# A change to a kernel

A Trainium2 kernel in raw Bass. Each change is traced through the code before it is run; then its result is given, and at the end why.

## The inputs

From the reference program:

~~~python
D_MODEL = 1024
BATCH = 1
SEQ = 512
DEPTH = 2
N_EVEN = (DEPTH + 1) // 2
N_ODD = DEPTH // 2
NORM_EPS = 1e-6
RG_WIDTH = D_MODEL
RG_HEADS = 8
RG_HEAD_DIM = RG_WIDTH // RG_HEADS
RG_CONV = 4
RG_C = 8.0
RG_CONV_LEFT = 2
SC_WIDTH = D_MODEL
SC_CONV = 3
SC_CONV_LEFT = 1
EVEN_IN = 2 * RG_WIDTH + 4 * SC_WIDTH
EVEN_MIX = RG_WIDTH + SC_WIDTH
GLA_HEADS = 4
GLA_KEY = D_MODEL // 2
GLA_VAL = D_MODEL
GLA_DK = GLA_KEY // GLA_HEADS
GLA_DV = GLA_VAL // GLA_HEADS
GLA_RANK = 16
GLA_NORMALIZER = 16.0
GLA_CHUNK = 64
ODD_IN = 2 * GLA_KEY + 2 * GLA_VAL + 2 * GLA_RANK
N_A_LAYERS = DEPTH // 2
N_B_LAYERS = DEPTH - N_A_LAYERS
HEAD_DIM = 64
SB_HEADS = D_MODEL // HEAD_DIM
NSA_HEADS = D_MODEL // HEAD_DIM
NSA_KV_HEADS = 4
NSA_GROUP = NSA_HEADS // NSA_KV_HEADS
N_BRANCHES = 3
ROPE_DIMS = HEAD_DIM // 4
ROPE_THETA = 500000.0
D_FF = -(-8 * D_MODEL // (3 * 256)) * 256
Q_BLOCK = 128
SEL_Q_BLOCK = 64
CMP_BLOCK = 32
CMP_STRIDE = 16
CMP_HIDDEN = 4 * HEAD_DIM
SEL_BLOCK = 64
def setup_inputs(seed=0):
    out = dict(first_inputs(seed))
    for name, value in second_inputs(seed + 1).items():
        if name != "x":
            out[name + "_2"] = value
    return out
def setup_inputs(seed=0):
    import zlib
    import numpy as np
    out = dict(_drawn_inputs(seed))
    spreads = {}
    factors = {'rg_gate_b': 8.0,
     'ffn1_norm_2': 8.0,
     'mix_norm_2': 6.218,
     'ffn2_norm_2': 8.0,
     'kv_norm_2': 8.0,
     'nsa_k_norm_2': 8.0,
     'cmp_pos_k_2': 8.0,
     'cmp_pos_v_2': 36.208,
     'nsa_q_norm_2': 8.0}
    for name, (base, spread) in spreads.items():
        noise = np.random.default_rng([zlib.crc32(name.encode()), seed]).standard_normal(out[name].shape)
        drawn = base * np.exp(spread * noise) if base else spread * noise
        out[name] = __import__('jax').numpy.asarray(drawn.astype(out[name].dtype))
    for name, factor in factors.items():
        out[name] = (out[name] * factor).astype(out[name].dtype)
    return out
~~~

## The kernel

This version passes the check below. Parts that the changes do not touch are left out, as marked.

~~~python
from contextlib import ExitStack
import numpy as np
import concourse.bass as bass
from concourse import mybir
F32 = mybir.dt.float32
BF16 = mybir.dt.bfloat16
F32R = mybir.dt.float32r
U32 = mybir.dt.uint32
ACT = mybir.ActivationFunctionType
ALU = mybir.AluOpType
AX = mybir.AxisListType.X
P = 128
# ... lines 13 to 18 left out
GLA_HEADS, GLA_DK, GLA_DV, GLA_RANK, GLA_CHUNK = 4, 128, 256, 16, 64
# ... lines 20 to 27 left out
RING = 4
HALVES = (12, 10)
SLOT = HALVES[0] * P
LOG_SET = "natural_log_exp_and_others"
SB_LATE = [6, 14, 15, 7]
def ffn_stream(which, layer):
    return [(f"{which}_{way}_{layer}_{half}", 2 * n if way == "in" else DT, (DT if way == "in" else n) * P)
            for half, n in enumerate(HALVES) for way in ("in", "out")]
STREAM = [
    ("even_in", 48, 8 * P), ("even_out", 16, 8 * P),
    ("odd_v", 4, 8 * P), ("odd_r", 8, 8 * P), ("odd_v2", 4, 8 * P), ("odd_qk", 8, 8 * P), ("odd_out", 8, 8 * P),
    *ffn_stream("ffn1", 0),
    ("sb_qk", 12, 8 * P), ("sb_v", 8, 8 * P), ("sb_late", 4, 8 * P), ("sb_out", 8, 8 * P),
    *ffn_stream("ffn2", 0),
    ("kv_c", 4, 8 * P), ("kv_kv", 8, 8 * P), ("cmp_w1", 8, 8 * P),
    *ffn_stream("ffn1", 1),
    ("nsa_q", 8, 8 * P), ("nsa_out", 8, 8 * P),
    *ffn_stream("ffn2", 1),
# ... lines 46 to 65 left out
const_landed consts_landed out_stored slots_used split_begun w_ready w_cast
# ... lines 67 to 71 left out
updates_done states_done o_done o_scaled o_turned o_wide mix_first
gate_scaled silu_done hidden_wide hidden_high hidden_ready
sb_copies sb_values z_done log_done sp_high sp_ready sums_ready later_done w_done pv_done sb_stored
c_moved xb_ready k_squares k_sums k_roots k_roped k_turned k_low k_high cmp_done cmp_silu cmp_turned cmp_copied cmp_out
kc_squares kc_sums kc_root kc_roped kc_turned
gates_mm gates_copied gates_turned gates_taken q_rotated q_copied q_cosines q_shifted norms_mm norms_read norm_scale norm_root
z2_done max_ready probs_ready coef_ready scaled turned low_half high_half attended mix_high mix_low
""".split()
ODD_OUT = ([(m, k) for k in range(6) for m in (0, 1)] + [(m, k) for m in (2, 3, 4) for k in range(6)]
           + [(m, k) for m in range(5) for k in (6, 7)] + [(m, k) for m in (5, 6, 7) for k in range(8)])
ODD_BANK = [6, 7, 0, 1, 2, 4, 5, 6]
EARLY = 5
EVEN_K = list(range(DT, 2 * DT - 1)) + list(range(DT - 1)) + [2 * DT - 1, DT - 1]
EVEN_OUT = ([(m, k) for m in range(EARLY) for k in EVEN_K[:-2]] + [(m, k) for m in range(EARLY) for k in EVEN_K[-2:]]
            + [(m, k) for m in range(EARLY, DT) for k in EVEN_K])
EVEN_BANK = [0, 1, 2, 4, 5, 6, 7, 0]
def build(nc, x_in, consts_in, gates_in, weights, out):
    ctx = ExitStack()
    with ctx:
        sem = {}
        for name in SIGNALS:
            sem[name] = ctx.enter_context(nc.semaphore(name))
        landed = [ctx.enter_context(nc.semaphore(f"slot_landed_{j}")) for j in range(RING)]
        x_landed = [ctx.enter_context(nc.semaphore(f"x_landed_{k}")) for k in range(DT)]
        gate_landed = [ctx.enter_context(nc.semaphore(f"gate_landed_{j}")) for j in range(2)]
        base = (nc.sbuf_base + 31) // 32 * 32
        place = {}
        end = [0]
        def put(name, cols):
            place[name] = end[0]
            end[0] += cols
        def at(name, cols, start, dt=F32):
            return nc.alloc_sbuf_tensor_at(name, [P, cols], dt, offset=base + 4 * start)
        def tiled(name, n, cols, start, dt=F32):
            return at(name, n * cols, start, dt)[:, :].rearrange("p (k t) -> p k t", t=cols)
        FREE = 19840
        ARENA = FREE + DT * T + 4 * SLOT
        for name, cols in (("consts", (N_CONSTS + 7) // 8 * 8), ("small", 16), ("masks", 2 * P), ("res", DT * T),
                           ("hi", DT * T), ("ring", RING * SLOT), ("root", T), ("rinv", T), ("acc", T), ("arena", ARENA)):
            put(name, cols)
        ARENA_AT = place["arena"]
        LO_AT = ARENA_AT + FREE
        W_AT = LO_AT + DT * T
        res = tiled("res", DT, T, place["res"])
        hi = tiled("hi", DT, T, place["hi"], F32R)
        lo = tiled("lo", DT, T, LO_AT, F32R)
# ... lines 118 to 124 stand in the diff
        small = at("small", 16, place["small"])
        troot, rtok, rtok2 = (small[:, n * TT:(n + 1) * TT] for n in range(3))
        arena = at("arena", ARENA, ARENA_AT)
        masks = at("masks", 4 * P, place["masks"], BF16)
        ident_1, causal_1, sb_neg_1 = (masks[:, n * P:(n + 1) * P] for n in range(3))
        neg_c_1 = masks[:, 3 * P:3 * P + TT * N_CMP]
        ps = ctx.enter_context(nc.psum_tensor("ps", [P, 8, 512], F32))
        def con(name):
            at, n = CONST_AT[name]
            return consts[:, at:at + n]
        ident, ones = con("ident"), con("ones")
        eps = con("eps")
        class Region:
            def __init__(self, start=0, limit=ARENA):
                self.at = start
                self.limit = limit
            def take(self, cols):
                a = self.at
                self.at += cols
                assert self.at <= self.limit, (self.at, self.limit)
                return arena[:, a:a + cols]
            def tiles(self, k, n=T):
                return self.take(k * n).rearrange("p (k t) -> p k t", t=n)
        first = {}
        n0 = 0
        for name, slots, cols in STREAM:
            first[name] = n0
            n0 += slots
        slots_of = {name: slots for name, slots, _ in STREAM}
        cols_of = {name: cols for name, _, cols in STREAM}
        def used(name, n):
            return n + (first[name] + 2)
        def ready(name, n):
            return n + (first[name] + RING)
        FINISH = ["odd_pre", "ffn1_0", "mix_0", "ffn2_0", "kv", "ffn1_1", "mix_1", "ffn2_1"]
        STATS = ["even_pre", "even_post", "odd_pre", "odd_post", "ffn1_0", "mix_0", "ffn2_0", "kv", "mix_1", "ffn2_1"]
        ROWS = [s for s in STATS if s != "mix_1"]
        TOKENS = ["odd_pre", "mix_0", "kv", "mix_1"]
        RES = {}
        n0 = 0
        for name, tiles in (("even_out", DT), ("odd_out", DT), ("ffn1_0", 2 * DT), ("sb_out", DT), ("ffn2_0", 2 * DT),
                            ("ffn1_1", 2 * DT), ("nsa_out", DT), ("ffn2_1", 2 * DT)):
            RES[name] = n0
            n0 += tiles
        def update_of(step, d):
            odd = (step + d) % 2
# ... lines 171 to 193 left out
        def low_x_dve(dve, f, t):
            dve.wait_ge(sem["x_high"], DT * FINISH.index(f) + t + 1)
            nc.vector.scalar_tensor_tensor(lo[:, t, :], res[:, t, :], con("g_" + f)[:, t:t + 1],
                                           hi[:, t, :].bitcast(F32), ALU.mult, ALU.subtract).then_inc(sem["x_low"], 1)
# ... lines 198 to 209 left out
        def sums_pe(pe, s):
            pe.wait_ge(sem["square_added"], DT * STATS.index(s) + DT)
            if s in TOKENS:
                for t in range(TT):
                    mm = nc.tensor.matmul(ps[:, TOKEN_BANK, 2 * t:2 * t + 2], acc[:, t * P:(t + 1) * P], ones[:, 0:2],
                                          start=True, stop=True)
                mm.then_inc(sem["token_sums"], 1)
            if s in ROWS:
                nc.tensor.matmul(ps[:, SUM_BANK, :], ones, acc[:, :], start=True, stop=True).then_inc(sem["sumsq_ready"], 1)
        def post_sums_pe(pe, s, last):
            if last:
                pe.wait_ge(sem["square_ready"], DT * STATS.index(s) + DT)
                nc.tensor.matmul(ps[:, SUM_BANK, :], ones, root[:, :], start=False, stop=True).then_inc(sem["sumsq_ready"], 1)
            else:
                pe.wait_ge(sem["square_added"], DT * STATS.index(s) + DT - 1)
                pe.wait_ge(sem["y_moved"], DT * (s == "odd_post") + DT - 1)
                nc.tensor.matmul(ps[:, SUM_BANK, :], ones, acc[:, :], start=True, stop=False)
        def rinv_act(act, s):
            if not s.endswith("post"):
                act.preload_act_table_set(LOG_SET)
            if s in TOKENS:
                act.wait_ge(sem["token_sums"], TOKENS.index(s) + 1)
                nc.scalar.activation(troot, ps[:, TOKEN_BANK, 0:2 * TT:2], ACT.Ln, bias=eps, scale=1.0 / D)\
                    .then_inc(sem["token_root"], 1)
            if s in ROWS:
                act.wait_ge(sem["sumsq_ready"], ROWS.index(s) + 1)
                nc.scalar.activation(root[:, :], ps[:, SUM_BANK, :], ACT.Ln, bias=eps, scale=1.0 / D)\
                    .then_inc(sem["root_ready"], 1)
            act.drain()
            if s in ROWS:
                nc.scalar.activation(rinv[:, :], root[:, :], ACT.Exp, scale=-0.5).then_inc(sem["rinv_ready"], 1)
            if s in TOKENS:
                nc.scalar.activation(rtok, troot, ACT.Exp, scale=-0.5).then_inc(sem["token_rinv"], 1)
        def rinv_dve(dve, s):
            if s in TOKENS:
                dve.wait_ge(sem["token_rinv"], TOKENS.index(s) + 1)
            if s in ROWS:
                dve.wait_ge(sem["rinv_ready"], ROWS.index(s) + 1)
        def sums_read(pe, s):
            pe.wait_ge(sem["token_root"], TOKENS.index(s) + 1)
            if s in ROWS:
                pe.wait_ge(sem["root_ready"], ROWS.index(s) + 1)
        def split_slot(pool, name, i, j):
            cols = cols_of[name]
            high, low = (out_hi, out_lo) if name == "odd_out" else (w_hi, w_lo)
            pool.wait_ge(landed[j], 16 * i + 16 * (first[name] // RING + 1))
# ... lines 256 to 262 stand in the diff
            nc.gpsimd.tensor_tensor(low[:, j % 2, 0:cols], ring[:, j, 0:cols], high[:, j % 2, 0:cols].bitcast(F32),
                                    ALU.subtract).then_inc(sem["w_ready"], 1)
        def split_pool(pool, *names):
            for name in names:
                with pool.Fori(0, slots_of[name] // RING) as i:
                    for j in range(RING):
                        split_slot(pool, name, i, j)
        def split_first(pool, name):
            for j in range(2):
                split_slot(pool, name, 0, j)
            for j in (2, 3):
                pool.wait_ge(landed[j], 16 * (first[name] // RING + 1))
                pool.wait_ge(sem["slots_used"], first[name] + j + 1)
                nc.gpsimd.tensor_copy(w_hi[:, j % 2, 0:cols_of[name]], ring[:, j, 0:cols_of[name]]).then_inc(sem["w_cast"], 1)
            pool.wait_ge(sem["w_ready"], ready(name, RING))
            if slots_of[name] > RING:
                with pool.Fori(0, slots_of[name] // RING - 1) as i:
                    for j in range(RING):
                        split_slot(pool, name, i + 1, j)
        def product(bank, j, kt, x_hi, x_lo, wait_tile=None, first_k=0, last_k=None):
            for k in range(first_k, kt if last_k is None else last_k):
                if wait_tile is not None:
                    wait_tile(k)
                w = slice(k * P, (k + 1) * P)
                nc.tensor.matmul(bank, w_hi[:, j % 2, w], x_hi[:, k, :], start=(k == 0), stop=False)
                nc.tensor.matmul(bank, w_hi[:, j % 2, w], x_lo[:, k, :], start=False, stop=False)
                mm = nc.tensor.matmul(bank, w_lo[:, j % 2, w], x_hi[:, k, :], start=False, stop=(k == kt - 1))
            if last_k is None:
                mm.then_inc(sem["slots_used"], 1)
        def token_product(pe, name, g, bank, halves=None, between={}):
            for j in range(RING):
                pe.wait_ge(sem["w_ready"], ready(name, RING * g + j + 1))
                for k2 in range(2):
                    k = 2 * j + k2
                    w = slice(k2 * 512, (k2 + 1) * 512)
                    if halves is not None:
                        halves[0](k)
                    for t in range(TT):
                        tok = slice(t * P, (t + 1) * P)
                        o = ps[:, bank + t, :]
                        nc.tensor.matmul(o, hi[:, k, tok], w_hi[:, j % 2, w], start=(k == 0), stop=False)
                        nc.tensor.matmul(o, hi[:, k, tok], w_lo[:, j % 2, w], start=False, stop=False)
                    if halves is not None:
                        halves[1](k)
                    for t in range(TT):
                        tok = slice(t * P, (t + 1) * P)
                        mm = nc.tensor.matmul(ps[:, bank + t, :], lo[:, k, tok], w_hi[:, j % 2, w], start=False,
# ... lines 310 to 313 left out
        def out_pe(pe, name, x_hi, x_lo, lows, free, banks=(4, 5, 6, 7)):
            def low_ready(k):
                return pe.wait_ge(sem["mix_low"], lows + k + 1)
            pe.wait_ge(sem["w_ready"], ready(name, 1))
            product(ps[:, banks[0], :], 0, DT, x_hi, x_lo, low_ready, last_k=DT - 1)
            pe.wait_ge(sem["w_ready"], ready(name, 2))
# ... lines 320 to 322 left out
            for m in range(2, DT):
                if m >= RING:
                    pe.wait_ge(sem[free[0]], free[1] + m - RING + 1)
                pe.wait_ge(sem["w_ready"], ready(name, m + 1))
# ... lines 327 to 329 left out
        ytmp = tiled("ytmp", DT, T, ARENA_AT + 16 * T)
        y_lo = tiled("y_lo", 16, T, ARENA_AT, F32R)
# ... lines 332 to 335 left out
        cv = ring[:, 0, 8 * P:SLOT]
        rg = [ring[:, 1 + d, 8 * P:SLOT] for d in range(2)]
        tg = [w_tails[:, d, 8 * P:SLOT] for d in range(2)]
        hg = [w_tails[:, 2 + d, 8 * P:SLOT] for d in range(2)]
        ig, ag = (r.tiles(2) for _ in range(2))
# ... lines 341 to 357 left out
        gq_3 = [r.tiles(2) for _ in (1, 2, 0)]
# ... lines 359 to 368 left out
        out_hi = tiled("out_hi", 2, 4 * T, ARENA_AT + OUT_AT, F32R)
        out_lo = tiled("out_lo", 2, 4 * T, ARENA_AT + OUT_AT + 2 * T, F32R)
        r = Region(FREE + DT * T)
        qk_cols = cols_of["odd_qk"]
        kstn = [r.tiles(2)]
        places = [r.take(GLA_DV)]
        r.at = FREE + DT * T + SLOT
        places_behind = [r.take(GLA_DV) for n in range(qk_cols // GLA_DV)]
        places += [r.take(GLA_DV) for n in range((3 * SLOT - SLOT - qk_cols) // GLA_DV)]
        r.at = FREE + DT * T + 3 * SLOT
# ... lines 379 to 399 left out
        hid_hi = tiled("hid_hi", HALVES[0], T, ARENA_AT + r.at, F32R)
        hid_lo = tiled("hid_lo", HALVES[0], T, ARENA_AT + r.at + HALVES[0] * T, F32R)
# ... lines 402 to 406 left out
        SB_COLS = [384, 384, 512]
# ... lines 408 to 410 left out
        mix_hi_s = tiled("mix_hi_s", DT, T, ARENA_AT, F32R)
        mix_lo_s = tiled("mix_lo_s", DT, T, ARENA_AT + DT * T, F32R)
        r.at = (r.at + 7) // 8 * 8
        sp_hi, sp_lo, lg_first = [], [], []
        for part in (sp_hi, sp_lo):
            for n, cols in enumerate((384, 384, 384, 512)):
                part.append(tiled(f"sp_{'hi' if part is sp_hi else 'lo'}_{n}", 2, cols, ARENA_AT + r.at, F32R))
                place_of = r.take(2 * cols).rearrange("p (e n) -> p e n", e=2)
# ... lines 419 to 423 left out
        lg, wb = (r.take(4 * T).rearrange("p (b e n) -> p b e n", b=2, e=2) for _ in range(2))
# ... lines 425 to 442 left out
        rope_c = [r.take(32) for _ in range(4)]
# ... lines 444 to 446 left out
        mix2_hi = tiled("mix2_hi", DT, T, ARENA_AT + KEPT, F32R)
        mix2_lo = tiled("mix2_lo", DT, T, ARENA_AT + r.at, F32R)
        GATE_ROWS = 112
        Q_BANK = [0, 1, 2, 3, 0, 1, 4, 6]
        gq, sq_q, q_t1 = (r.tiles(2) for _ in range(3))
# ... lines 452 to 455 left out
        ssq, rq, nr = (r.take(TT * 16).rearrange("p (t h) -> p t h", t=TT) for _ in range(3))
        gts = r.tiles(TT, 48)
        w_gates = tiled("w_gates_r", DT, GATE_ROWS, ARENA_AT + r.at, F32R)
        r.take(DT * GATE_ROWS)
        gate_halves = r.take(48)
        zmx, bias, psm, coef = (r.take(16).rearrange("p (b i e) -> p b i e", b=4, i=2) for _ in range(4))
        zmx_c, psm_c, coef_c = (r.take(8).rearrange("p (e t) -> p e t", e=2) for _ in range(3))
# ... lines 463 to 475 left out
        def _(sp):
            def even_weight(i, s):
                cols = cols_of["even_in"]
                sp.dma_start(ring[:, s % RING, 0:cols], weights["even_in"][12 * i + s]).then_inc(landed[s % RING], 16)
# ... lines 480 to 492 left out
            for s in range(RING, 12):
                sp.wait_ge(sem["w_ready"], s + 1)
                even_weight(0, s)
            for name, slots, cols in STREAM:
                if name == "even_in":
                    with sp.Fori(0, RG_HEADS // 2 - 1) as i:
                        for jj in range(2):
                            sp.wait_ge(sem["even_channel_done"], 2 * i + (jj + 3))
                            gate_weight(i + 1, jj)
                            for n in range(6):
                                s = 6 * jj + n
                                sp.wait_ge(sem["w_ready"], 12 * i + (s + 13))
                                even_weight(i + 1, s)
                    continue
                with sp.Fori(0, slots // RING) as i:
                    for j in range(RING):
                        sp.wait_ge(sem["w_ready"], RING * i + (first[name] + j + 1))
                        sp.dma_start(ring[:, j, 0:cols], weights[name][RING * i + j]).then_inc(landed[j], 16)
# ... lines 511 to 515 left out
        def _(pe):
# ... lines 517 to 521 left out
            def first_products():
                for o, k in ([(0, k) for k in range(5)] + [(1, 0), (0, 5), (1, 1), (0, 6), (1, 2), (0, 7)]
                             + [(1, k) for k in range(3, DT)]):
                    if k == 0:
                        pe.wait_ge(sem["w_ready"], ready("even_in", o + 1))
# ... lines 527 to 529 left out
                    nc.tensor.matmul(ps[:, o, :], w_hi[:, o, w], plain_hi[:, k, :], start=(k == 0), stop=False)
                    nc.tensor.matmul(ps[:, o, :], w_lo[:, o, w], plain_hi[:, k, :], start=False, stop=False)
                    if o == 0:
                        pe.wait_ge(sem["plain_low"], k + 1)
                    mm = nc.tensor.matmul(ps[:, o, :], w_hi[:, o, w], plain_lo[:, k, :], start=False, stop=(k == DT - 1))
# ... lines 535 to 544 left out
            def even_channel(i, jj, c=None):
# ... lines 546 to 548 left out
                for n in range(2 if c == 0 else 0, 6):
# ... lines 550 to 552 left out
                    pe.wait_ge(sem["w_ready"], 12 * i + ready("even_in", s + 1))
# ... lines 554 to 566 left out
            with pe.Fori(0, RG_HEADS // 2 - 1) as i:
# ... lines 568 to 570 left out
            for n, (m, k) in enumerate(EVEN_OUT):
                if m == 3 and k == EVEN_K[0]:
                    pe.wait_ge(sem["gates_read"], 1 + RG_HEADS)
                if n % 8 == 0:
                    pe.wait_ge(sem["w_ready"], ready("even_out", n // 8 + 1))
# ... lines 576 to 585 left out
                nc.tensor.matmul(bank, w_hi[:, j, w], x_hi, start=(k == EVEN_K[0]), stop=False)
                nc.tensor.matmul(bank, w_lo[:, j, w], x_hi, start=False, stop=False)
                mm = nc.tensor.matmul(bank, w_hi[:, j, w], y_lo[:, k, :], start=False, stop=(k == EVEN_K[-1]))
# ... lines 589 to 601 left out
            for m in range(DT):
# ... lines 603 to 608 left out
                pe.wait_ge(sem["w_ready"], ready("odd_r", m + 1))
# ... lines 610 to 672 left out
            def gla_out(h):
# ... lines 674 to 678 left out
                for t in range(TT):
                    c = slice(t * P, (t + 1) * P)
                    cols = slice(t % 2 * GLA_DV, (t % 2 + 1) * GLA_DV)
                    for d in range(2):
                        nc.tensor.matmul(ps[:, 4 + t // 2, cols], st[h % 2][d][:, c], v_o[:, t, h * GLA_DV:(h + 1) * GLA_DV],
                                         start=(d == 0), stop=False, skip_group_check=True)
                    for d in range(2):
                        for half in range(2):
# ... lines 687 to 689 left out
                            mm = nc.tensor.matmul(ps[GLA_CHUNK * half:GLA_CHUNK * (half + 1), 4 + t // 2, cols],
# ... lines 691 to 702 left out
            for j in range(DT):
# ... lines 704 to 713 left out
                pe.wait_ge(sem["w_ready"], ready("odd_qk", j + 1))
# ... lines 715 to 727 left out
            def odd_out(n0, n1):
                for n in range(n0, n1):
                    m, k = ODD_OUT[n]
                    if n % 8 == 0:
                        pe.wait_ge(sem["w_ready"], ready("odd_out", n // 8 + 1))
# ... lines 733 to 775 left out
            def ffn_pe(which, layer, nth, stats=True, between=None):
                ffn = f"{which}_{layer}"
                tile_ready = x_ready(pe, ffn)
                for half, n in enumerate(HALVES):
                    before = FT * nth + HALVES[0] * half
                    name = f"{which}_in_{layer}_{half}"
                    def way_in(i, first_group):
                        for j in range(RING):
                            if j % 2 == 0:
                                pe.wait_ge(sem["hidden_ready"], 2 * i + (before + j // 2 + 1))
                            pe.wait_ge(sem["w_ready"], RING * i + ready(name, j + 1))
# ... lines 787 to 791 left out
                    if half == 0 and ffn == "ffn1_0":
                        high_ready, low_ready = halves_ready(pe, ffn)
                        for j in range(RING):
                            pe.wait_ge(sem["w_ready"], ready(name, j + 1))
                            for k in (2 * j, 2 * j + 1):
                                high_ready(k)
                                for m in range(RING):
                                    w = slice((k % 2 * RING + m) * P, (k % 2 * RING + m + 1) * P)
                                    nc.tensor.matmul(ps[:, m, :], w_hi[:, j % 2, w], hi[:, k, :], start=(k == 0), stop=False)
                                    nc.tensor.matmul(ps[:, m, :], w_lo[:, j % 2, w], hi[:, k, :], start=False, stop=False)
                                low_ready(k)
                                for m in range(RING):
                                    w = slice((k % 2 * RING + m) * P, (k % 2 * RING + m + 1) * P)
                                    mm = nc.tensor.matmul(ps[:, m, :], w_hi[:, j % 2, w], lo[:, k, :], start=False,
                                                          stop=(k == DT - 1))
                            mm.then_inc(sem["slots_used"], 1)
                        for j in range(2):
                            pe.wait_ge(sem["w_ready"], RING + ready(name, j + 1))
# ... lines 810 to 813 left out
                        for j in (2, 3):
                            pe.wait_ge(sem["w_ready"], RING + ready(name, j + 1))
# ... lines 816 to 819 left out
                    with pe.Fori(0, n // 2 - peeled) as i:
                        way_in(i + peeled if peeled else i, False)
                    name_out = f"{which}_out_{layer}_{half}"
                    with pe.Fori(0, 2) as i:
                        for j in range(RING):
                            pe.wait_ge(sem["res_done"], RING * i + (RES[ffn] + DT * half + j + 1 - RING))
                            pe.wait_ge(sem["w_ready"], RING * i + ready(name_out, j + 1))
                            product(ps[:, 4 + j, :], j, n, hid_hi, hid_lo,
                                    (lambda k: pe.wait_ge(sem["hidden_ready"], before + k + 3)) if j == 0 else None)
            ffn_pe("ffn1", 0, 0)
            tile_ready = x_ready(pe, "mix_0")
            for n in range(12):
                pe.wait_ge(sem["proj_copied"], DT + n - RING + 1)
                pe.wait_ge(sem["w_ready"], ready("sb_qk", n + 1))
# ... lines 834 to 840 left out
            def sb_late(n):
# ... lines 842 to 845 left out
                pe.wait_ge(sem["w_ready"], ready("sb_late", n + 1))
# ... lines 847 to 880 left out
                                                      start=False, stop=True, skip_group_check=True)
                mm.then_inc(sem["later_done"], 1)
            def sb_attend(s):
                p, x = s // 3, s % 3
                pe.wait_ge(sem["w_done"], s + 1)
                if x == 0 and p >= 2:
                    pe.wait_ge(sem["mix_low"], DT + p - 1)
                if x == 0 and p < 2:
                    pe.wait_ge(sem["proj_copied"], DT + 15 + p)
                for i, t in enumerate(SB_TILES[x]):
                    for e in range(2):
                        mm = nc.tensor.matmul(ps[64 * e:64 * e + 64, 6 + p % 2, t * P:T],
                                              v_s[:, t, (2 * p + e) * HD:(2 * p + e + 1) * HD],
                                              wb[:, s % 2, e, SB_AT[t]:SB_AT[t] + T - t * P],
                                              start=(x == i == 0), stop=True, skip_group_check=True)
                mm.then_inc(sem["pv_done"], 1)
            sb_late(0)
            sb_late(1)
            sb_scores(0)
            sb_late(2)
            sb_scores(1)
            sb_late(3)
            pe.wait_ge(sem["sums_ready"], 1)
            for s in range(1, SB_STEPS + 2):
                if s - 1 < SB_STEPS:
                    sb_later(s - 1)
                if s + 1 < SB_STEPS:
                    sb_scores(s + 1)
                if 0 <= s - 2:
                    sb_attend(s - 2)
            out_pe(pe, "sb_out", mix_hi_s, mix_lo_s, DT, ("res_done", RES["sb_out"]))
            ffn_pe("ffn2", 0, 1)
            tile_ready = x_ready(pe, "kv")
            for m in range(4):
                pe.wait_ge(sem["w_ready"], ready("kv_c", m + 1))
                product(ps[:, m, :], m, DT, hi, lo, tile_ready if m == 0 else None)
                if m == 0:
                    sums_pe(pe, "kv")
            sums_read(pe, "kv")
            token_product(pe, "kv_kv", 0, 4)
            pe.wait_ge(sem["c_moved"], 4)
            token_product(pe, "kv_kv", 1, 0)
            def cmp_hidden(c):
                pe.wait_ge(sem["k_squares"], TT)
                pe.wait_ge(sem["xb_ready"], c + 1)
                for m in range(16):
                    s = 4 * c + m // 4
# ... lines 928 to 934 stand in the diff
            def keys_turn(n):
                pe.wait_ge(sem["k_roped"], 1)
                if n > 0:
                    pe.wait_ge(sem["k_low"], n)
                    pe.wait_ge(sem["k_high"], n)
                for m in (2 * n, 2 * n + 1):
                    for t in range(TT):
                        mm = nc.tensor.transpose(ps[:, 6 + m % 2, t * P:(t + 1) * P], kk[:, t, m * P:(m + 1) * P], ident)
                mm.then_inc(sem["k_turned"], 1)
            cmp_hidden(0)
            keys_turn(0)
            cmp_hidden(1)
            keys_turn(1)
            def cmp_rest(j):
                if j == 0:
                    pe.wait_ge(sem["cmp_silu"], 2)
                    for c in range(2):
                        for mt in range(2):
                            at = (2 * c + mt) * 124
                            mm = nc.tensor.transpose(ps[:, 4, at:at + 124], hs[0:124, c, mt * P:(mt + 1) * P],
                                                     ident[0:124, 0:124])
                    mm.then_inc(sem["cmp_turned"], 1)
                elif j == 1:
                    pe.wait_ge(sem["cmp_copied"], 1)
                    for c, w2 in enumerate(("w2_k", "w2_v")):
                        for g in range(KV_HEADS):
                            for mt in range(2):
                                mm = nc.tensor.matmul(ps[0:N_CMP, 5, c * 256 + g * HD:c * 256 + (g + 1) * HD],
                                                      hid_c[:, c, mt, g * N_CMP:(g + 1) * N_CMP],
                                                      con(w2)[:, mt * 64:(mt + 1) * 64], start=(mt == 0), stop=(mt == 1))
                    mm.then_inc(sem["cmp_out"], 1)
                elif j == 3:
                    pe.wait_ge(sem["kc_roped"], 1)
                    pe.wait_ge(sem["k_low"], 2)
                    pe.wait_ge(sem["k_high"], 2)
                    for pair in range(2):
                        mm = nc.tensor.transpose(ps[:, 6, pair * N_CMP:(pair + 1) * N_CMP],
                                                 kcn[0:N_CMP, pair * P:(pair + 1) * P], ident[0:N_CMP, 0:N_CMP])
                    mm.then_inc(sem["kc_turned"], 1)
            pe.wait_ge(sem["v_copied"], 5 * TT)
            ffn_pe("ffn1", 1, 2, stats=False, between=cmp_rest)
            tile_ready = x_ready(pe, "mix_1")
            def q_norms(m):
                pe.wait_ge(sem["q_copied"], m + 1)
                if m == 4:
                    pe.wait_ge(sem["norms_read"], 1)
# ... lines 981 to 998 left out
            def q_tile(m):
# ... lines 1000 to 1005 left out
                pe.wait_ge(sem["w_ready"], ready("nsa_q", m + 1))
# ... lines 1007 to 1036 left out
            def nsa_turn(s):
                p, kind, _ = nsa_step(s)
# ... lines 1039 to 1051 left out
            def nsa_attend(s):
                p, kind, _ = nsa_step(s)
# ... lines 1054 to 1098 left out
            ffn_pe("ffn2", 1, 3)
        @block.scalar
        def _(act):
# ... lines 1102 to 1161 left out
            with act.Fori(0, RG_HEADS // 2 - 2) as i:
# ... lines 1163 to 1283 left out
            def ffn_act(which, layer, nth, stats=True, after=None):
                if stats:
                    rinv_act(act, f"{which}_{layer}")
                for half, n in enumerate(HALVES):
# ... lines 1288 to 1296 left out
                    peeled = 2 if (which, layer, half) == ("ffn1", 0, 0) else 0
# ... lines 1298 to 1300 left out
                    with act.Fori(0, n // 2 - peeled) as i:
                        hidden(i + peeled if peeled else i, (0, 2))
                if after:
                    for t in range(DT):
                        finish_act(act, after, t, RES[f"{which}_{layer}"] + DT + t)
            ffn_act("ffn1", 0, 0, after="mix_0")
# ... lines 1307 to 1336 left out
            for t in range(DT):
                finish_act(act, "ffn2_0", t, RES["sb_out"] + t)
            ffn_act("ffn2", 0, 1, after="kv")
# ... lines 1340 to 1349 left out
            act.wait_ge(sem["slots_used"], used("kv_kv", RING))
# ... lines 1351 to 1358 left out
            move_v("kv_kv", 1, 0, v_sw)
# ... lines 1360 to 1380 left out
            ffn_act("ffn1", 1, 2, stats=False, after="mix_1")
# ... lines 1382 to 1413 left out
            def nsa_probs(s):
# ... lines 1415 to 1421 left out
                for i, (br, t, at) in enumerate(NSA_PARTS[kind]):
                    for e in range(2):
                        cols = slice(at, at + (t + 1) * P)
                        nc.scalar.activation(pr_of(s, e)[:, cols], ps[:, slot + e, cols], ACT.Exp,
# ... lines 1426 to 1449 left out
            ffn_act("ffn2", 1, 3)
        @block.vector
        def _(dve):
# ... lines 1453 to 1480 left out
            V.tensor_tensor(w_lo[:, 0, 0:cols_of["even_in"]], ring[:, 0, 0:cols_of["even_in"]],
                            w_hi[:, 0, 0:cols_of["even_in"]].bitcast(F32), ALU.subtract).then_inc(sem["w_ready"], 1)
            for k in range(DT):
                dve.wait_ge(sem["plain_high"], k + 1)
                V.scalar_tensor_tensor(plain_lo[:, k, :], res[:, k, :], con("g_even_pre")[:, k:k + 1],
                                       plain_hi[:, k, :].bitcast(F32), ALU.mult, ALU.subtract).then_inc(sem["plain_low"], 1)
# ... lines 1487 to 1491 left out
            def even_dve(i, jj, c=None):
# ... lines 1493 to 1497 left out
                def even_low(k):
                    dve.wait_ge(sem["even_high"], k + 1)
                    V.tensor_tensor(lo[:, k, :], even_tmp[k % 2], hi[:, k, :].bitcast(F32), ALU.subtract)\
# ... lines 1501 to 1578 left out
            def y_low_dve(n, k):
                x_hi = hi[:, k, :] if k < DT else lo[:, k - DT, :]
                dve.wait_ge(sem["y_high"], n + 1)
                V.tensor_tensor(y_lo[:, k, :], y_even[:, k, :], x_hi.bitcast(F32), ALU.subtract).then_inc(sem["y_low"], 1)
            for jj in range(2):
                even_dve(0, jj, jj)
            with dve.Fori(0, RG_HEADS // 2 - 2) as i:
# ... lines 1586 to 1592 left out
            def post_norm(y, s, gain, f, name, casts):
# ... lines 1594 to 1599 left out
                def low_slot(j):
                    cols = cols_of[name]
                    dve.wait_ge(sem["w_cast"], casts + j - 1)
                    V.tensor_tensor(w_lo[:, j % 2, 0:cols], ring[:, j, 0:cols], w_hi[:, j % 2, 0:cols].bitcast(F32),
                                    ALU.subtract).then_inc(sem["w_ready"], 1)
# ... lines 1605 to 1623 left out
            V.tensor_tensor(w_lr_lo[:, :], con("w_lr"), w_lr_hi[:, :].bitcast(F32), ALU.subtract).then_inc(sem["weights_gained"], 1)
# ... lines 1625 to 1629 left out
            V.tensor_tensor(w_gate_r[64:96, :], gate[64:96, :], gate_hi[64:96, :].bitcast(F32), ALU.subtract)
# ... lines 1631 to 1637 left out
            V.tensor_tensor(lr_t[32:64, :], lr_f[0:32, :], lr_t[0:32, :].bitcast(F32), ALU.subtract).then_inc(sem["lr_ready"], 1)
# ... lines 1639 to 1642 left out
            def gla_sums(h):
                dve.wait_ge(sem["gate_log"], h + 1)
                V.scalar_tensor_tensor(gq_3[h % 3][:, :, :], gq_3[h % 3][:, :, :], 0.0, tb[:, :, :], ALU.min, ALU.subtract)
# ... lines 1646 to 1698 left out
            def gla_low(h):
                for e in range(2):
                    dve.wait_ge(sem["mix_high"], 2 * h + e + 1)
                    V.tensor_tensor(lo[:, 2 * h + e, :], hn[h % 2][e], hi[:, 2 * h + e, :].bitcast(F32), ALU.subtract)\
# ... lines 1703 to 1747 left out
            def ffn_dve(which, layer, nth, stats=True, after=None, between=None):
                ffn = f"{which}_{layer}"
                if stats:
                    rinv_dve(dve, ffn)
                for half, n in enumerate(HALVES):
                    before = FT * nth + HALVES[0] * half
                    name = f"{which}_in_{layer}_{half}"
                    def hidden(i, all_four=False, banks=((0, 1), (2, 3)), order=(0, 1)):
                        for nth, j in enumerate(order):
# ... lines 1757 to 1766 left out
                            V.tensor_tensor(hid_lo[:, 2 * i + j, :], wide[:, j, :],
                                            hid_hi[:, 2 * i + j, :].bitcast(F32), ALU.subtract)\
# ... lines 1769 to 1776 left out
                    with dve.Fori(0, n // 2 - peeled) as i:
                        hidden(i + peeled if peeled else i)
                    name_out = f"{which}_out_{layer}_{half}"
# ... lines 1780 to 1786 left out
            ffn_dve("ffn1", 0, 0, after="mix_0")
# ... lines 1788 to 1802 left out
            def sb_softplus(s):
                p, x = s // 3, s % 3
                cols = SB_COLS[x]
# ... lines 1806 to 1808 left out
                V.scalar_tensor_tensor(l, ps[:, SB_BANK[x]:SB_BANK[x] + 2, 0:cols], 0.0, l, ALU.max, ALU.add)
# ... lines 1810 to 1817 left out
                for e in range(2):
                    V.tensor_tensor(low[:, e, :], l[:, e, :], high[:, e, :].bitcast(F32), ALU.subtract)\
                        .then_inc(sem["sp_ready"], 1)
            def sb_store(p):
# ... lines 1822 to 1824 left out
                V.tensor_tensor(mix_lo_s[:, p, :], ps[:, 6 + p % 2, :], mix_hi_s[:, p, :].bitcast(F32), ALU.subtract)\
# ... lines 1826 to 1843 left out
            add_dve("sb_out", "ffn2_0")
            ffn_dve("ffn2", 0, 1, after="kv")
            rinv_dve(dve, "kv")
            for m in range(4):
                c, pair = m // 2, m % 2
                dve.wait_ge(sem["slots_used"], used("kv_c", m + 1))
# ... lines 1850 to 1854 left out
            def rotate(x, cos, sin, tmp):
# ... lines 1856 to 1862 left out
                V.tensor_tensor(low, a, b, ALU.subtract)
# ... lines 1864 to 1921 left out
            ffn_dve("ffn1", 1, 2, stats=False, after="mix_1", between=keys_c)
# ... lines 1923 to 1930 left out
            V.tensor_tensor(w_gates[:, :, 64:112], raw, w_gates[:, :, 0:48].bitcast(F32), ALU.subtract)\
# ... lines 1932 to 1966 left out
            def nsa_maxima(s):
# ... lines 1968 to 1970 left out
                if kind == NSA_KINDS - 1:
# ... lines 1972 to 1976 left out
                    V.tensor_tensor(pr_c[:, :, :, :], z, zmx_c.rearrange("p e (t o) -> p e t o", o=1)
                                    .to_broadcast([P, 2, TT, N_CMP]), ALU.subtract)
# ... lines 1979 to 1996 left out
            def nsa_coef(s):
                p, kind, _ = nsa_step(s)
# ... lines 1999 to 2021 left out
            def nsa_mix_low(p):
                dve.wait_ge(sem["mix_high"], DT + p + 1)
                V.tensor_tensor(mix2_lo[:, p, :], ps[:, 6 + p % 2, :], mix2_hi[:, p, :].bitcast(F32), ALU.subtract)\
# ... lines 2025 to 2036 left out
                if compressed:
                    nsa_coef(it + 1)
                if it + 2 < NSA_STEPS:
                    nsa_maxima(it + 2)
                if 0 <= it + 1 < NSA_STEPS and not compressed:
                    nsa_coef(it + 1)
                if 0 <= it - 1 < NSA_STEPS and not compressed:
                    nsa_low_half(it - 1)
                if 0 <= it - 4 and (it - 4) % NSA_KINDS == NSA_KINDS - 1:
                    nsa_mix_low((it - 4) // NSA_KINDS)
                if it == 1:
                    dve.wait_ge(sem["q_copied"], DT)
                if it <= 4:
                    q_shift(DT - 1, it - 1)
                if it == 5:
                    q_sum(DT - 1)
                if it == 6:
                    q_scales(1)
                    dve.drain()
            add_dve("nsa_out", "ffn2_1")
            ffn_dve("ffn2", 1, 3)
        @block.gpsimd
        def _(pool):
            G = nc.gpsimd
            pool.sem_inc(sem["w_ready"], RING)
            cols = cols_of["even_in"]
            pool.wait_ge(landed[0], 16)
            pool.wait_ge(sem["slots_used"], 1)
            G.tensor_copy(w_hi[:, 0, 0:cols], ring[:, 0, 0:cols]).then_inc(sem["w_cast"], 1)
            pool.wait_ge(sem["w_ready"], ready("even_in", 1))
            for j in range(1, RING):
                split_slot(pool, "even_in", 0, j)
            with pool.Fori(0, slots_of["even_in"] // RING - 1) as i:
                for j in range(RING):
                    split_slot(pool, "even_in", i + 1, j)
            pool.wait_ge(sem["consts_landed"], 16)
            for dst, name in ((ident_1, "ident"), (causal_1, "causal_neg"), (sb_neg_1, "sb_neg"), (neg_c_1, "neg_c")):
                G.tensor_copy(dst, con(name))
            split_pool(pool, "even_out")
            split_first(pool, "odd_v")
            split_pool(pool, "odd_r", "odd_v2", "odd_qk")
            pool.wait_ge(sem["kst_turned"], GLA_HEADS)
            pool.wait_ge(sem["scores_done"], GLA_HEADS)
            split_slot(pool, "odd_out", 0, 0)
            pool.wait_ge(sem["o_done"], 2 * (GLA_HEADS - 1))
            for j in range(1, 2 * RING):
# ... lines 2083 to 2090 stand in the diff
                pool.wait_ge(sem["q_copied"], m + 1)
                if m >= 2:
                    pool.wait_ge(sem["q_rotated"], m - 1)
                G.tensor_tensor(q_t1[:, m % 2, :], gq[:, m % 2, :], con("cos"), ALU.mult).then_inc(sem["q_cosines"], 1)
            for m in range(DT - 1):
                if m + 2 < DT:
                    split_slot(pool, "nsa_q", (m + 2) // RING, (m + 2) % RING)
                q_cosine(m)
            split_slot(pool, "nsa_out", 0, 0)
            def nsa_scale(s):
                p, kind, _ = nsa_step(s)
                pool.wait_ge(sem["coef_ready"], s + 1)
                if kind == NSA_KINDS - 1:
                    G.tensor_tensor(pr_c[:, :, :, :], pr_c[:, :, :, :], coef_c.rearrange("p e (t o) -> p e t o", o=1)
                                    .to_broadcast([P, 2, TT, N_CMP]), ALU.mult).then_inc(sem["scaled"], 1)
                    return
                for i, (br, t, at) in enumerate(NSA_PARTS[kind]):
                    for e in range(2):
                        part = pr_of(s, e)[:, at:at + (t + 1) * P]
                        op = G.tensor_scalar(part, part, coef[:, s % 4, i, e:e + 1], None, ALU.mult)
                op.then_inc(sem["scaled"], 1)
            nsa_scale(0)
            nsa_scale(1)
            q_cosine(DT - 1)
            for s in range(2, NSA_STEPS):
                nsa_scale(s)
            for n in range(1, DT):
                split_slot(pool, "nsa_out", n // RING, n % RING)
            split_pool(pool, *(name for name, _, _ in ffn_stream("ffn2", 1)))
def by_tiles(w):
    k, m = w.shape
    return w.reshape(k // P, P, m // P, P).transpose(2, 1, 0, 3).reshape(m // P, P, k)
def by_columns(w):
    k, m = w.shape
    return w.reshape(4, 2, P, m // 512, 512).transpose(3, 0, 2, 1, 4).reshape(m // 128, P, 1024)
def col(v):
    return v.reshape(-1, P).T
KEY_ORDER = np.concatenate([np.arange(0, 8), np.arange(16, 40), np.arange(8, 16), np.arange(40, 64)])
def key_order(w):
    return w.reshape(w.shape[0], -1, HD)[:, :, KEY_ORDER].reshape(w.shape)
def tables():
    f = np.float32
    t = {}
    a, b = np.arange(P)[:, None], np.arange(P)[None, :]
    t["ident"] = (a == b).astype(f)
    t["ones"] = np.ones((P, P), f)
# ... lines 2137 to 2170 left out
def kernel(**inputs):
# ... lines 2172 to 2219 left out
    for which in ("ffn1", "ffn2"):
        for layer in range(2):
            both = by_tiles(a[f"{which}_w_in_2"][layer]).reshape(2, FT, P, D).transpose(1, 0, 2, 3)
            down = a[f"{which}_w_out_2"][layer]
            for half, n in enumerate(HALVES):
                tiles = slice(HALVES[0] * half, HALVES[0] * half + n)
                w[f"{which}_in_{layer}_{half}"] = both[tiles].reshape(2 * n, P, D)
                if (which, layer, half) == ("ffn1", 0, 0):
                    first = w[f"{which}_in_{layer}_{half}"][0:RING].reshape(RING, P, RING, 2, P)
                    w[f"{which}_in_{layer}_{half}"][0:RING] = first.transpose(2, 1, 3, 0, 4).reshape(RING, P, D)
                w[f"{which}_out_{layer}_{half}"] = by_tiles(down[tiles.start * P:tiles.stop * P])
# ... lines 2231 to 2234 left out
    w["sb_out"] = by_tiles(a["sb_w_out_2"][0])
    kv = a["nsa_w_kv_2"]
    part = [kv[:, 256 * i:256 * (i + 1)] for i in range(6)]
    w["kv_c"] = by_tiles(np.concatenate([part[0], part[1]], 1))
    w["kv_kv"] = by_columns(np.concatenate([key_order(part[2]), key_order(part[4]), part[3], part[5]], 1))
    w["cmp_w1"] = np.concatenate([a[n].reshape(4, 4, P, 2, P).transpose(0, 2, 1, 3, 4).reshape(4, P, 1024)
# ... lines 2241 to 2249 left out
    build(nc, aps["x"], aps["consts"], aps["gates"], {name: aps[name] for name, _, _ in STREAM}, out)
# ... lines 2251 to 2253 left out
~~~

## The check

Each version is built for the chip and then run in the instruction-level simulator with its race detector on. The run must end, and the outputs must be finite and agree with the reference within bounds. A version can fail by a data race, a semaphore race, a deadlock, NaN or inf, wrong values, a read of memory that it has not written, or a refusal by the build. The simulator fills memory that was never written with NaN and refuses most reads of bytes that still belong to an earlier tile.

## Change 1, to the kernel above

~~~diff
--- before.py
+++ after.py
@@ -118,7 +118,8 @@
         ring = tiled("ring", RING, SLOT, place["ring"])
         w_hi = tiled("w_hi", 2, SLOT, W_AT, F32R)
         w_lo = tiled("w_lo", 2, SLOT, W_AT + 2 * SLOT, F32R)
-        w_raw = tiled("w_raw", 2, SLOT, W_AT)
+        w_raw = tiled("w_raw", 4, SLOT, W_AT)
+        RAW_AT = (0, 1, 3, 1, 3, 1, 3, 1)
         w_tails = tiled("w_tails", 4, SLOT, W_AT)
         consts = at("consts", N_CONSTS, place["consts"])
         root, rinv, acc = (at(name, T, place[name]) for name in ("root", "rinv", "acc"))
@@ -256,7 +257,7 @@
             pool.wait_ge(sem["slots_used"], RING * i + (first[name] + j + 1))
             pool.sem_inc(sem["split_begun"], 1)
             if name == "cmp_w1":
-                nc.gpsimd.tensor_copy(w_raw[:, j % 2, 0:cols], ring[:, j, 0:cols]).then_inc(sem["w_ready"], 1)
+                nc.gpsimd.tensor_copy(w_raw[:, RAW_AT[RING * i + j], 0:cols], ring[:, j, 0:cols]).then_inc(sem["w_ready"], 1)
                 return
             nc.gpsimd.tensor_copy(high[:, j % 2, 0:cols], ring[:, j, 0:cols])
             pool.drain()
@@ -928,7 +929,7 @@
                     if m % 4 == 0:
                         pe.wait_ge(sem["w_ready"], ready("cmp_w1", s + 1))
                     mm = nc.tensor.matmul(ps[0:124, 4 + c, 0:256], xb[:, c, m, :],
-                                          w_raw[:, s % 2, m % 4 * 256:m % 4 * 256 + 256], start=(m == 0), stop=(m == 15))
+                                          w_raw[:, RAW_AT[s], m % 4 * 256:m % 4 * 256 + 256], start=(m == 0), stop=(m == 15))
                     if m % 4 == 3:
                         mm.then_inc(sem["slots_used"], 1)
                 pe.drain().then_inc(sem["cmp_done"], 1)
@@ -2083,8 +2084,23 @@
                 split_slot(pool, "odd_out", j // RING, j % RING)
             split_first(pool, "ffn1_in_0_0")
             split_pool(pool, *(name for name, _, _ in ffn_stream("ffn1", 0)[1:]), "sb_qk", "sb_v", "sb_late",
-                       "sb_out", *(name for name, _, _ in ffn_stream("ffn2", 0)), "kv_c", "kv_kv", "cmp_w1",
-                       *(name for name, _, _ in ffn_stream("ffn1", 1)))
+                       "sb_out", *(name for name, _, _ in ffn_stream("ffn2", 0)), "kv_c", "kv_kv")
+            for n in range(7):
+                split_slot(pool, "cmp_w1", n // RING, n % RING)
+            behind_raw, cols = ffn_stream("ffn1", 1)[0][0], cols_of[ffn_stream("ffn1", 1)[0][0]]
+            pool.wait_ge(landed[0], 16 * (first[behind_raw] // RING + 1))
+            nc.gpsimd.tensor_copy(w_hi[:, 0, 0:cols], ring[:, 0, 0:cols])
+            split_slot(pool, "cmp_w1", 1, 3)
+            pool.drain()
+            nc.gpsimd.tensor_tensor(w_lo[:, 0, 0:cols], ring[:, 0, 0:cols], w_hi[:, 0, 0:cols].bitcast(F32),
+                                    ALU.subtract).then_inc(sem["w_ready"], 1)
+            for n in range(1, slots_of[behind_raw]):
+                if n < RING:
+                    split_slot(pool, behind_raw, 0, n)
+            with pool.Fori(0, slots_of[behind_raw] // RING - 1) as i:
+                for j in range(RING):
+                    split_slot(pool, behind_raw, i + 1, j)
+            split_pool(pool, *(name for name, _, _ in ffn_stream("ffn1", 1)[1:]))
             split_slot(pool, "nsa_q", 0, 0)
             split_slot(pool, "nsa_q", 0, 1)
             def q_cosine(m):
~~~

### Trace

1. The hunks in order.
 - Hunk 1: `w_raw` grows from 2 to 4 slots at `W_AT`, and `RAW_AT = (0, 1, 3, 1, 3, 1, 3, 1)` is added.
 - Hunk 2: the GpSimd copy of a `cmp_w1` slot writes `w_raw[:, RAW_AT[RING * i + j]]` and increments `w_ready`.
 - Hunk 3: the PE read in `cmp_hidden` uses `RAW_AT[s]`; banks 4 and 5 are unchanged.
 - Hunk 4: the pool queue unrolls `cmp_w1`. Slot 0 of `ffn1_in_1_0` is split by hand around `cmp_w1` slot 7, without the `slots_used` wait and without the `split_begun` increment. The rest of that stream follows, then the later streams. Semaphores: `landed`, `slots_used`, `split_begun`, `w_ready`.

2. Bytes of the wider view. `SLOT` is 12 * 128 = 1536 fp32 columns. `w_hi` covers W_AT + 0..3071 and `w_lo` covers 3072..6143. Hence raw 0 is `w_hi` slot 0, raw 1 is `w_hi` slot 1, raw 2 is `w_lo` slot 0, raw 3 is `w_lo` slot 1. `ARENA = FREE + DT * T + 4 * SLOT` ends exactly at W_AT + 6144. No bytes are added and the view stays inside. `w_tails` already covers the same range.

3. Is the table index a Python integer? `RAW_AT[RING * i + j]` would fail on a `Fori` register. Under the new code `cmp_w1` is reached only by `split_slot(pool, "cmp_w1", n // RING, n % RING)` for n = 0..6 and by `split_slot(pool, "cmp_w1", 1, 3)`. `cmp_w1` has left the `split_pool` list. The index runs 0..7 over an 8-entry tuple. In `cmp_hidden`, `s = 4 * c + m // 4` with c in 0, 1 and m in 0..15 also gives 0..7. Writer and reader use the same entry for each s.

4. Meaning of the `slots_used` wait. `used(name, n)` is n + first + 2, so the wait `first + n + 1` made for slot n equals `used(name, n - 1)`: slots through n - 2 are consumed. Call first["cmp_w1"] F and G = F + 8.
 - s=0 writes raw 0 and needs F+1: `kv_kv` 6 consumed. `kv_kv` 7 may still be read, but it lies in `w_hi` 1 and `w_lo` 1, which are raw 1 and raw 3. Disjoint.
 - s=1 writes raw 1 with F+2: `kv_kv` 7 consumed.
 - s=2 writes raw 3, which is `w_lo` 1. Its last reader was `kv_kv` 7, already ordered; F+3 also shows s=0 consumed.
 - s=3 writes raw 1, last held by s=1, and F+4 shows s=1 consumed.
 - s=4 writes raw 3 over s=2 with F+5; s=5 writes raw 1 over s=3 with F+6; s=6 writes raw 3 over s=4 with F+7; s=7 writes raw 1 over s=5 with F+8.
 Each overwritten slot is the one two back, as the wait proves.

5. Does the early high half collide? `tensor_copy(w_hi[:, 0, 0:cols], ring[:, 0, 0:cols])` writes raw 0. Among the `cmp_w1` slots only s=0 lives there. The pool queue passed F+3 before s=2, so the PE matmul that ended s=0 has completed. At that moment PE may read s=5 (raw 1) or s=6 (raw 3). `cols` is 8 * 128 = 1024, inside slot 0. No overlap.

6. Does the early low half collide? `w_lo[:, 0]` is raw 2, which the table never names. Its last printed reader is `kv_kv` 6, passed by the F+1 wait. The subtraction may run while PE still reads s=6 or s=7, in raw 3 and raw 1. Disjoint.

7. Has ring slot 0 landed, and can that wait block? SP issues slot G once `w_ready` reaches `first + j + 1` = G+1. The sequence starts with `sem_inc(w_ready, RING)`, so G+1 means G-3 slots split, the last being `cmp_w1` 4. The pool queue has already issued slots 0..6, whose increments do not depend on this wait. SP's earlier item, the DMA of `cmp_w1` 7, needs only `cmp_w1` 3 split. The wait value `16 * (first // RING + 1)` equals the one from `split_slot` with i=0. It cannot be met by another DMA: slot G+4 into ring 0 needs `w_ready` G+5, which the subtraction's own increment supplies. No cycle.

8. Order of `w_ready`. Counting RING, the s=7 copy brings it to G+4 and the subtraction to G+5. PE waits `ready("cmp_w1", 8)` = G+4 and `ready("ffn1_in_1_0", 1)` = G+5. `pool.drain()` stands between the s=7 copy and the subtraction, so both earlier copies finish before the subtraction starts and the order is fixed. The same drain covers the GpSimd read of `w_hi[:, 0]` just written; each core also keeps its own 16 partitions here, which the Trainium skill's GPSIMD page gives as the case where cross-core staleness does not arise. SP's DMA of G+3 into ring 3 waits for G+4, which the s=7 copy that reads ring 3 posts. The copy of ring 0 is protected until G+5.

9. Does the wait of s=7 still get met? It needs F+8, that is s=5 consumed. PE consumes s=5 after `ready("cmp_w1", 6)`, already posted. The PE waits ahead of it in `cmp_hidden` and `keys_turn`, `k_squares`, `xb_ready` and `k_roped`, take nothing from slot G. Closed.

10. Continuation of the stream. Slots 1, 2, 3 go through `split_slot(pool, behind_raw, 0, n)`. Slot 1 writes `w_hi` 1 and `w_lo` 1 and waits G+2: `cmp_w1` 7 consumed, so raw 1 and raw 3 are free. Slot 2 writes slot pair 0 and waits G+3: slot G consumed. There are 24 slots, so `Fori(0, 5)` with `i + 1` covers 4..23; `split_first` uses the same expression. `[1:]` then gives the out and second-half streams in order. None is skipped or doubled. Rebinding `cols` harms no later printed pool line.

11. Legality. Both new GpSimd operations use SBUF operands, 1024 columns, with the `F32R` output and `.bitcast(F32)` input of the ordinary split. The fp32 matmul operand from `w_raw` keeps its dtype; 1024 columns fit every slot. `w_lo` slot 1 is written before PE reads it as raw 3, so no unwritten bytes are read.

12. The missing increment of `split_begun`. Slot G formerly gave one; now every later count is lower by one. A waiter with an absolute value beyond G-1 slots would hang or meet a later increment. No printed line waits on it. Printed paths already skip it: the hand-written slot 0 of `even_in` and slots 2 and 3 in `split_first`. The count is therefore not a plain slot number, but this does not show where any waits lie. The question stays open.

13. Could another tensor live in the tail half of `W_AT` during `cmp_w1`? Region lines for that phase are partly left out. `w_lo` 1 is written by `kv_kv` before and by the FFN after, so a tenant would have to fit between; nothing printed places one. Columns 1024..1535 of every slot stay untouched.

14. Weighing. The riskiest new access is the write of `w_hi[:, 0]` with no `slots_used` wait of its own; it is closed by the wait inside `split_slot` for s=2 and by `RAW_AT` never returning to 0. The low half is closed by raw 2 never being used. Queue order, ring landing and `w_ready` counts all agree. The remaining risk is an unprinted late waiter on `split_begun`, which would show as a hang. The printed lines point to a pass.

Verdict before the run: it passes the check (chance of passing: 79 in 100).

### Result

The version passed the check. It also gave the right result on a Trainium2 chip.

## Why change 1 passed

A near version failed with a data race:

~~~text
RaceCondition: Single-core race (core 0)
READ(w_hi_53) without proper synchronization with prior op WRITE(w_hi_53) which is Pool instruction #532, but this READ is only synchronized with Pool instructions through #530.
Prior Instruction I-16747 :  PL TensorCopy wait:S[slot_landed_0]>=1088 out=[dt.float32r@w_hi_53_set:[[3072, 128], [1, 1024]]] in=[dt.float32@ring_52_set:[[6144, 128], [1, 1024]]] 
Current Instruction I-16752 :  PL TensorTensor out=[dt.float32r@w_lo_54_set:[[3072, 128], [1, 1024]]] in=[dt.float32@ring_52_set:[[6144, 128], [1, 1024]], dt.float32@w_hi_53_set:[[3072, 128], [1, 1024]]] op=AluOpType.subtract  update:S[w_ready]++1
~~~

From that version to this one:

~~~diff
--- before.py
+++ after.py
@@ -2092,4 +2092,5 @@
             nc.gpsimd.tensor_copy(w_hi[:, 0, 0:cols], ring[:, 0, 0:cols])
             split_slot(pool, "cmp_w1", 1, 3)
+            pool.drain()
             nc.gpsimd.tensor_tensor(w_lo[:, 0, 0:cols], ring[:, 0, 0:cols], w_hi[:, 0, 0:cols].bitcast(F32),
                                     ALU.subtract).then_inc(sem["w_ready"], 1)
~~~

The easiest place to break was the split of `ffn1_in_1_0` slot 0, now done by hand. The ordinary split copies into `high`, calls `pool.drain()`, then subtracts. Here `split_slot(pool, "cmp_w1", 1, 3)` stands between the two halves, and its `cmp_w1` branch returns before the drain in `split_slot`. The added `pool.drain()` after it is therefore all that orders the write of `w_hi[:, 0, 0:cols]` before the subtraction reads it.

The near version lacks only that line. Its message names the pair: TensorCopy I-16747 writes `w_hi_53`, and TensorTensor I-16752 reads it, synchronized only through Pool #530 while the write is #532. The wait value fits: the stream starts at 260 + 8 = 268, and 16 * (268 // 4 + 1) = 1088. The rule, from the message, is that Pool queue order alone does not order a write before a later read. The near version on a chip: not run.

The placement holds separately. `RAW_AT` uses raw 0 once, and the wait inside `split_slot` for s=2 proves s=0 consumed before `w_hi` slot 0 is rewritten. Raw 2, which is `w_lo` slot 0, is never named. Raw 1 and raw 3 are overwritten only after their last readers.

The trace in hindsight. The forecast was right. Step 8 decided it, by placing `pool.drain()` between the copy and the subtraction; steps 4 to 6 closed the reuse of slots.

Step 4 is false in "Each overwritten slot is the one two back": s=2 overwrites `w_lo` 1, last held by `kv_kv` 7, three back, and F+3 covers it.

Step 8 is false in "gives as the case where cross-core staleness does not arise": the GPSIMD page warns about partitions a different core wrote and clears no other case. The near version was reported on exactly such a pair, so the drain was needed for the check.

Steps 12 and 13 rested on left-out lines; the pass settles that no `split_begun` waiter hangs and that no tenant of those bytes broke this run.

To carry over. When a copy and the subtraction that reads its output are pulled apart on the GpSimd queue, check that a drain, or a wait that proves the copy complete, still stands between them, since an inserted call may return before its own drain.
